# Earlier load of the per-layer-embedding gate weight, and its norm-gain fold moved to the Scalar engine in the expert stage

A Trainium2 kernel in raw Bass, reviewed for correctness before it was run.

## The reference

~~~python
import jax
import jax.numpy as jnp
from jax import lax
import numpy as np
D_MODEL = 1024
BATCH = 1
SEQ = 1024
DEPTH = 1
PLE_DIM = 256
GDN_HEADS = 4
GDN_HEAD_DIM = 128
GDN_WIDTH = GDN_HEADS * GDN_HEAD_DIM
GDN_CONV = 4
GDN_CHUNK = 64
SB_HEADS = 8
SB_HEAD_DIM = 64
SB_WIDTH = SB_HEADS * SB_HEAD_DIM
SB_BLOCK = 128
D_MIX = GDN_WIDTH + SB_WIDTH
IN_COLS = 4 * GDN_WIDTH + 2 * GDN_HEADS + 3 * SB_WIDTH
N_GROUPS = 8
EXPERTS_PER_GROUP = 8
N_EXPERTS = N_GROUPS * EXPERTS_PER_GROUP
TOP_K = 2
D_EXPERT = D_MODEL // 4
MOE_BLOCK = 128
EPS = 1e-6
kernel_name = 'hybrid_gdn_stickbreak_hmoe_block'
def rms_norm(x, w):
    xf = x.astype(jnp.float32)
    y = xf * lax.rsqrt(jnp.mean(xf * xf, axis=-1, keepdims=True) + EPS)
    return (y * w.astype(jnp.float32)).astype(x.dtype)
def l2_normalize(x):
    return x * lax.rsqrt(jnp.sum(x * x, axis=-1, keepdims=True) + EPS)
def causal_depthwise_conv_silu(u, w):
    k_width, channels = w.shape
    y = lax.conv_general_dilated(
        u, w[:, None, :].astype(u.dtype), window_strides=(1,),
        padding=[(k_width - 1, 0)], dimension_numbers=('NWC', 'WIO', 'NWC'),
        feature_group_count=channels)
    return jax.nn.silu(y)
def gated_deltanet(qkv, z, b, a, conv_w, a_log, dt_bias, norm_w):
    bsz, seq, _ = qkv.shape
    H, Dh, C = GDN_HEADS, GDN_HEAD_DIM, GDN_CHUNK
    n_chunks = seq // C
    qkv = causal_depthwise_conv_silu(qkv, conv_w).astype(jnp.float32)
    q, k, v = jnp.split(qkv, 3, axis=-1)
    q = l2_normalize(q.reshape(bsz, seq, H, Dh)) * (Dh ** -0.5)
    k = l2_normalize(k.reshape(bsz, seq, H, Dh))
    v = v.reshape(bsz, seq, H, Dh)
    beta = jax.nn.sigmoid(b.astype(jnp.float32))
    g = -jnp.exp(a_log.astype(jnp.float32)) * jax.nn.softplus(
        a.astype(jnp.float32) + dt_bias.astype(jnp.float32))
    def to_chunks(t):
        t = t.reshape((bsz, n_chunks, C, H) + t.shape[3:])
        return jnp.moveaxis(t, 3, 1)
    q, k, v, beta, g = (to_chunks(t) for t in (q, k, v, beta, g))
    gc = jnp.cumsum(g, axis=-1)
    incl = jnp.tril(jnp.ones((C, C), dtype=bool))
    strict = jnp.tril(jnp.ones((C, C), dtype=bool), k=-1)
    decay = jnp.exp(jnp.where(incl, gc[..., :, None] - gc[..., None, :], -jnp.inf))
    kk = jnp.einsum('bhnid,bhnjd->bhnij', k, k)
    lower = jnp.where(strict, beta[..., None] * kk * decay, 0.0)
    eye = jnp.eye(C, dtype=jnp.float32)
    rhs = jnp.concatenate([v * beta[..., None], k * (beta * jnp.exp(gc))[..., None]], axis=-1)
    sol = lax.linalg.triangular_solve(lower + eye, rhs, left_side=True, lower=True,
                                      unit_diagonal=True)
    u, w = sol[..., :Dh], sol[..., Dh:]
    qk = jnp.einsum('bhnid,bhnjd->bhnij', q, k) * decay
    xs = tuple(jnp.moveaxis(t, 2, 0) for t in (q, k, u, w, gc, qk))
    def chunk_step(state, inp):
        q_c, k_c, u_c, w_c, gc_c, qk_c = inp
        v_new = u_c - jnp.einsum('bhck,bhkv->bhcv', w_c, state)
        o_c = (jnp.einsum('bhck,bhkv->bhcv', q_c * jnp.exp(gc_c)[..., None], state)
               + jnp.einsum('bhcs,bhsv->bhcv', qk_c, v_new))
        g_last = gc_c[..., -1:]
        state = (state * jnp.exp(g_last)[..., None]
                 + jnp.einsum('bhck,bhcv->bhkv', k_c * jnp.exp(g_last - gc_c)[..., None], v_new))
        return state, o_c
    state0 = jnp.zeros((bsz, H, Dh, Dh), jnp.float32)
    _, o = lax.scan(chunk_step, state0, xs)
    o = jnp.transpose(o, (1, 0, 3, 2, 4)).reshape(bsz, seq, H, Dh)
    zf = z.astype(jnp.float32).reshape(bsz, seq, H, Dh)
    o = rms_norm(o, norm_w) * jax.nn.silu(zf)
    return o.reshape(bsz, seq, GDN_WIDTH)
def stick_breaking_attention(q, k, v):
    bsz, seq, _ = q.shape
    H, Dh = SB_HEADS, SB_HEAD_DIM
    def heads(t):
        return t.astype(jnp.float32).reshape(bsz, seq, H, Dh).transpose(0, 2, 1, 3)
    qh = heads(q) * (Dh ** -0.5)
    kh = heads(k)
    vh = heads(v)
    outs = []
    for blk in range(seq // SB_BLOCK):
        start, end = blk * SB_BLOCK, (blk + 1) * SB_BLOCK
        logits = jnp.einsum('bhtd,bhsd->bhts', qh[:, :, start:end], kh[:, :, :end])
        causal = jnp.arange(end)[None, :] < (start + jnp.arange(SB_BLOCK))[:, None]
        log_remain = jnp.where(causal, jax.nn.log_sigmoid(-logits), 0.0)
        log_after = lax.cumsum(log_remain, axis=3, reverse=True) - log_remain
        weights = jnp.where(causal, jnp.exp(jax.nn.log_sigmoid(logits) + log_after), 0.0)
        outs.append(jnp.einsum('bhts,bhsd->bhtd', weights, vh[:, :, :end]))
    o = jnp.concatenate(outs, axis=2)
    return o.transpose(0, 2, 1, 3)
def hierarchical_moe(h, w_rg, b_rg, w_re, b_re, w_gate, w_up, w_down):
    bsz, seq, d = h.shape
    n_tok = bsz * seq
    ht = h.reshape(n_tok, d)
    hf = ht.astype(jnp.float32)
    group_prob = jax.nn.softmax(hf @ w_rg.astype(jnp.float32) + b_rg.astype(jnp.float32), axis=-1)
    group_w, group_idx = lax.top_k(group_prob, 1)
    expert_logits = (hf @ w_re.astype(jnp.float32) + b_re.astype(jnp.float32)).reshape(
        n_tok, N_GROUPS, EXPERTS_PER_GROUP)
    in_group = jnp.take_along_axis(expert_logits, group_idx[:, :, None], axis=1)[:, 0]
    expert_prob = jax.nn.softmax(in_group, axis=-1)
    expert_w, expert_idx = lax.top_k(expert_prob, TOP_K)
    expert_w = expert_w / jnp.sum(expert_w, axis=-1, keepdims=True)
    gate = group_w * expert_w
    expert_id = group_idx * EXPERTS_PER_GROUP + expert_idx
    n_assign = n_tok * TOP_K
    eid = expert_id.reshape(n_assign)
    tok = jnp.repeat(jnp.arange(n_tok, dtype=jnp.int32), TOP_K)
    wts = gate.reshape(n_assign)
    order = jnp.argsort(eid)
    eid_s, tok_s, wts_s = eid[order], tok[order], wts[order]
    counts = jnp.bincount(eid, length=N_EXPERTS)
    starts = jnp.cumsum(counts) - counts
    padded = (counts + MOE_BLOCK - 1) // MOE_BLOCK * MOE_BLOCK
    padded_end = jnp.cumsum(padded)
    padded_start = padded_end - padded
    dest = padded_start[eid_s] + (jnp.arange(n_assign) - starts[eid_s])
    n_blocks = (n_assign + MOE_BLOCK - 1) // MOE_BLOCK + N_EXPERTS
    n_rows = n_blocks * MOE_BLOCK
    buf = jnp.zeros((n_rows, d), ht.dtype).at[dest].set(ht[tok_s])
    block_expert = jnp.minimum(
        jnp.searchsorted(padded_end, jnp.arange(n_blocks) * MOE_BLOCK, side='right'),
        N_EXPERTS - 1)
    def expert_block(args):
        xb, e = args
        hidden = jax.nn.silu(xb @ w_gate[e]) * (xb @ w_up[e])
        return hidden @ w_down[e]
    y_buf = lax.map(expert_block, (buf.reshape(n_blocks, MOE_BLOCK, d), block_expert))
    y_buf = y_buf.reshape(n_rows, d)
    out = jnp.zeros((n_tok, d), jnp.float32).at[tok_s].add(
        y_buf[dest].astype(jnp.float32) * wts_s[:, None])
    return out.reshape(bsz, seq, d).astype(h.dtype)
def setup_inputs(seed: int = 0) -> dict:
    key = jax.random.key(seed)
    ks = jax.random.split(key, 22)
    f32 = jnp.float32
    def normal(k, shape, scale):
        return jax.random.normal(k, shape, f32) * scale
    def gain(k, shape):
        return 1.0 + 0.02 * jax.random.normal(k, shape, f32)
    return {
        'x': normal(ks[0], (BATCH, SEQ, D_MODEL), 1.0),
        'p': normal(ks[1], (DEPTH, BATCH, SEQ, PLE_DIM), 1.0),
        'ln_mix': gain(ks[2], (DEPTH, D_MODEL)),
        'w_in': normal(ks[3], (DEPTH, D_MODEL, IN_COLS), D_MODEL ** -0.5),
        'conv_w': normal(ks[4], (DEPTH, GDN_CONV, 3 * GDN_WIDTH), GDN_CONV ** -0.5),
        'a_log': jnp.log(jax.random.uniform(ks[5], (DEPTH, GDN_HEADS), f32, 1.0, 16.0)),
        'dt_bias': normal(ks[6], (DEPTH, GDN_HEADS), 0.1),
        'gdn_norm_w': gain(ks[7], (DEPTH, GDN_HEAD_DIM)),
        'sb_norm_w': gain(ks[8], (DEPTH, SB_HEAD_DIM)),
        'w_out': normal(ks[9], (DEPTH, D_MIX, D_MODEL), D_MIX ** -0.5),
        'ln_moe': gain(ks[10], (DEPTH, D_MODEL)),
        'w_router_group': normal(ks[11], (DEPTH, D_MODEL, N_GROUPS), D_MODEL ** -0.5),
        'b_router_group': normal(ks[12], (DEPTH, N_GROUPS), 0.01),
        'w_router_expert': normal(ks[13], (DEPTH, D_MODEL, N_EXPERTS), D_MODEL ** -0.5),
        'b_router_expert': normal(ks[14], (DEPTH, N_EXPERTS), 0.01),
        'w_expert_gate': normal(ks[15], (DEPTH, N_EXPERTS, D_MODEL, D_EXPERT), D_MODEL ** -0.5),
        'w_expert_up': normal(ks[16], (DEPTH, N_EXPERTS, D_MODEL, D_EXPERT), D_MODEL ** -0.5),
        'w_expert_down': normal(ks[17], (DEPTH, N_EXPERTS, D_EXPERT, D_MODEL), D_EXPERT ** -0.5),
        'ln_ple': gain(ks[18], (DEPTH, D_MODEL)),
        'w_ple_gate': normal(ks[19], (DEPTH, D_MODEL, D_MODEL), D_MODEL ** -0.5),
        'w_ple_proj': normal(ks[20], (DEPTH, PLE_DIM, D_MODEL), PLE_DIM ** -0.5),
        'ln_final': gain(ks[21], (D_MODEL,)),
    }
def reference(x, p, ln_mix, w_in, conv_w, a_log, dt_bias, gdn_norm_w, sb_norm_w, w_out,
              ln_moe, w_router_group, b_router_group, w_router_expert, b_router_expert,
              w_expert_gate, w_expert_up, w_expert_down, ln_ple, w_ple_gate, w_ple_proj,
              ln_final):
    bsz, seq, _ = x.shape
    splits = np.cumsum([3 * GDN_WIDTH, GDN_WIDTH, GDN_HEADS, GDN_HEADS, SB_WIDTH, SB_WIDTH]).tolist()
    for i in range(DEPTH):
        h = rms_norm(x, ln_mix[i])
        proj = jnp.einsum('bsd,dc->bsc', h, w_in[i])
        gdn_qkv, gdn_z, gdn_b, gdn_a, sb_q, sb_k, sb_v = jnp.split(proj, splits, axis=-1)
        gdn_out = gated_deltanet(gdn_qkv, gdn_z, gdn_b, gdn_a, conv_w[i], a_log[i],
                                 dt_bias[i], gdn_norm_w[i])
        sb_out = rms_norm(stick_breaking_attention(sb_q, sb_k, sb_v), sb_norm_w[i])
        sb_out = sb_out.reshape(bsz, seq, SB_WIDTH)
        mixed = jnp.concatenate([gdn_out.astype(x.dtype), sb_out.astype(x.dtype)], axis=-1)
        x = x + jnp.einsum('bsc,cd->bsd', mixed, w_out[i])
        x = x + hierarchical_moe(rms_norm(x, ln_moe[i]), w_router_group[i], b_router_group[i],
                                 w_router_expert[i], b_router_expert[i], w_expert_gate[i],
                                 w_expert_up[i], w_expert_down[i])
        hp = rms_norm(x, ln_ple[i])
        ple_gate = jax.nn.sigmoid(jnp.einsum('bsd,de->bse', hp, w_ple_gate[i]).astype(jnp.float32))
        ple = jnp.einsum('bsp,pd->bsd', p[i], w_ple_proj[i]).astype(jnp.float32)
        x = x + (ple_gate * ple).astype(x.dtype)
    return rms_norm(x, ln_final)
_drawn_inputs = setup_inputs
def setup_inputs(seed=0):
    import zlib
    import numpy as np
    out = dict(_drawn_inputs(seed))
    spreads = {}
    factors = {'a_log': 5.089,
     'dt_bias': 8.0,
     'gdn_norm_w': 5.471,
     'sb_norm_w': 3.176,
     'ln_moe': 3.077,
     'b_router_group': 6.598,
     'b_router_expert': 6.183,
     'ln_ple': 8.0,
     'ln_final': 2.748}
    for name, (base, spread) in spreads.items():
        noise = np.random.default_rng([zlib.crc32(name.encode()), seed]).standard_normal(out[name].shape)
        drawn = base * np.exp(spread * noise) if base else spread * noise
        out[name] = jnp.asarray(drawn.astype(out[name].dtype))
    for name, factor in factors.items():
        out[name] = (out[name] * factor).astype(out[name].dtype)
    return out
~~~

## The kernel before

This version passed the check below.

Parts that the change does not touch are left out, as marked.

~~~python
import numpy as np
import concourse.bass as bass
from concourse import mybir
from contextlib import ExitStack
F32 = mybir.dt.float32
BF16 = mybir.dt.bfloat16
I32 = mybir.dt.int32
U32 = mybir.dt.uint32
ALU = mybir.AluOpType
ACT = mybir.ActivationFunctionType
AX = mybir.AxisListType
ds = bass.ds
P = 128
SEQ, D = 1024, 1024
NT = SEQ // P
KT = D // P
GH, GD, CONV = 4, 128, 4
GW = GH * GD
SH, SD = 8, 64
SW = SH * SD
C_Z = 3 * GW
C_BA = C_Z + GW
C_SQ = C_BA + 2 * GH
C_SV = C_SQ + 2 * SW
IN_COLS = C_SV + SW
NQK = 2 * GH
NQKV = 3 * GH
NSQK = 2 * SW // P
TH = NT * GH
NG, EPG, NE, DE, PLE = 8, 8, 64, 256, 256
EPS = 1e-6
LEVELS = 7
def shape_constants():
    i = np.arange(P)
    row, col = i[:, None], i[None, :]
    consts = {
        "c_ident": np.eye(P, dtype=np.float32),
# ... lines 38 to 47 left out
def stage_norm_and_project(nc, A, S):
# ... lines 49 to 53 left out
    with ExitStack() as ctx:
        sb = lambda n, s, d=F32: ctx.enter_context(nc.sbuf_tensor(n, s, d))
        pb = lambda n, s, d=F32: ctx.enter_context(nc.psum_tensor(n, s, d))
        sems = []
        def sem(n):
            sems.append(nc.alloc_semaphore(n))
# ... lines 60 to 76 left out
        with nc.Block() as block:
# ... lines 78 to 103 left out
            def _(dve):
# ... lines 105 to 107 left out
                for t in range(NT + 1):
                    if t < NT:
                        dve.wait_ge(rs_done, t + 1)
                        if t >= 2:
                            dve.wait_ge(tr_done, t - 1)
                        dve.tensor_scalar(xn[:, t % 2, :], x_sb[:, t, :], rsx[:, t:t + 1], None, ALU.mult).then_inc(xn_done, 1)
                    if t >= 1:
                        u = t - 1
# ... lines 116 to 142 left out
        NCT = NQKV + NSQK
# ... lines 144 to 154 left out
        with nc.Block() as block:
# ... lines 156 to 238 left out
            def _(act):
# ... lines 240 to 242 left out
                def conv_and_silu(ct, s, nth):
                    act.wait_ge(ch_done, ct + 1)
                    act.wait_ge(conv_done, ct + 1)
                    act.activation(u_sb[:, s, CONV - 1:], ps[s], ACT.Copy).then_inc(ch_copied, 1)
                    act.wait_ge(conv_done, ct + 3)
                    act.wait_ge(y_stored[s], nth * 16 + 16)
# ... lines 249 to 259 left out
                with act.Fori(0, NSQK // 2) as j:
                    for s in range(2):
                        act.wait_ge(ch_done, 2 * j + NQKV + s + 1)
                        act.wait_ge(y_stored[s], (j + NQKV // 2) * 16 + 16)
                        act.activation(y_sb[:, s], ps[s], ACT.Copy).then_inc(ch_copied, 1)
                for n in range(2):
                    for t in range(NT):
                        act.wait_ge(tok_done, n * NT + t + 1)
                        out, f = (z_sb, ACT.Silu) if n == 0 else (v_sb, ACT.Copy)
                        act.activation(out[:, t, :], psk[t % 2][:], f).then_inc(tok_read, 1)
            @block.vector
            def _(dve):
# ... lines 272 to 276 left out
                with dve.Fori(0, NQKV // 2) as j:
                    for s in range(2):
# ... lines 279 to 281 left out
                        dve.tensor_scalar(cacc[:], u_sb[:, s, CONV - 1:], taps[:, CONV - 1, ds(ct, 1)],
                                          None, ALU.mult).then_inc(conv_step, 1)
                        for i in range(CONV - 1):
                            dve.wait_ge(conv_step, ct * (CONV - 1) + (i + 1))
# ... lines 286 to 293 left out
def stage_gates(nc, A, S):
# ... lines 295 to 297 left out
    with ExitStack() as ctx:
        sb = lambda n, s, d=F32: ctx.enter_context(nc.sbuf_tensor(n, s, d))
        pb = lambda n, s, d=F32: ctx.enter_context(nc.psum_tensor(n, s, d))
        sem = lambda n: ctx.enter_context(nc.semaphore(n))
# ... lines 302 to 326 left out
        VPRE = 17
        with nc.Block() as block:
# ... lines 329 to 334 left out
            def _(act):
                act.wait_ge(hp_in, 32)
                act.activation(rate[:], hp[:, 0, :], ACT.Exp).then_inc(a_step, 1)
                act.wait_ge(v_step, 2)
                act.activation(y[:], mag[:], ACT.Exp, scale=-1.0).then_inc(a_step, 1)
                act.wait_ge(v_step, 3)
                act.activation(lu[:], u[:], ACT.Ln).then_inc(a_step, 1)
# ... lines 342 to 356 left out
            def _(dve):
# ... lines 358 to 366 left out
                dve.wait_ge(a_step, 2)
                link(dve.tensor_scalar(u[:], y[:], 1.0, None, ALU.add))
                link(dve.tensor_scalar(rt[:], ssq_sb[:], EPS, None, ALU.add))
                link(dve.tensor_scalar(um[:], u[:], -1.0, 1e-30, ALU.add, ALU.max))
                link(dve.reciprocal(um[:], um[:]))
# ... lines 372 to 381 left out
                link(dve.reciprocal(rt[:], rt[:]))
                dve.tensor_scalar(th(r_q), rt[:, :, 0:GH], GD ** -0.5, None, ALU.mult)
                dve.tensor_copy(th(r_k), rt[:, :, GH:NQK])
                link(dve.scalar_tensor_tensor(th(nb_k), beta[:], -1.0, rt[:, :, GH:NQK], ALU.mult, ALU.mult))
# ... lines 386 to 402 left out
                for c in range(NT + 1):
                    if c < NT:
# ... lines 405 to 410 left out
                        dve.wait_ge(diff_done, 2 * c + 1)
                        dve.tensor_scalar(dec[:, c % 2], dec[:, c % 2], 0.0, None, ALU.min).then_inc(diff_done, 1)
                    if c >= 1:
                        matrices(c - 1)
# ... lines 415 to 440 left out
STRIPS = [(t, c0, min(c0 + 512, (t + 1) * P)) for t in range(NT) for c0 in ((512, 0) if t >= 4 else (0,))]
NS = len(STRIPS)
def stage_mixers(nc, A, S):
# ... lines 444 to 450 left out
    with ExitStack() as ctx:
        sb = lambda n, s, d=F32: ctx.enter_context(nc.sbuf_tensor(n, s, d))
        pb = lambda n, s, d=F32: ctx.enter_context(nc.psum_tensor(n, s, d))
        sem = lambda n: ctx.enter_context(nc.semaphore(n))
        gst = sb("gst", [P, 2, NQKV, P])
        LT, X, XT, Y = (sb(n, [P, GH, P]) for n in ("LT", "X", "XT", "Y"))
        QKT, vb, kd, qe, ke, R, VN = (sb(n, [P, GH, P]) for n in ("QKT", "vb", "kd", "qe", "ke", "Rr", "VN"))
        St, Sg = sb("St", [P, GH, P]), sb("Sg", [P, GH, P])
        GA, GB, GC = (pb(n, [P, GH, P]) for n in ("GA", "GB", "GC"))
# ... lines 460 to 467 left out
        LB = [pb(f"LB{i}", [P, 512]) for i in range(2)]
        TB = [pb(f"TB{i}", [P, 512]) for i in range(2)]
        OB = pb("OB", [P, NT, SD])
# ... lines 471 to 483 left out
        STEPS = NS + 3
        LV = LEVELS - 1
# ... lines 486 to 492 left out
        with nc.Block() as block:
# ... lines 494 to 623 left out
            def _(act):
                flat = lambda x: x[:].rearrange("p h n -> p (h n)")
                def breaks(i, k):
# ... lines 627 to 629 left out
                    act.wait_ge(w_done, i * NS + (k + 1))
                    act.activation(rem[:, k % 2, 0:n], LB[k % 2][:, 0:n], ACT.Sigmoid, scale=-SD ** -0.5)
                    act.activation(brk[:, k % 2, 0:n], LB[k % 2][:, 0:n], ACT.Sigmoid, scale=SD ** -0.5).then_inc(sig_done, 1)
                def evacuate(i, k):
                    t, c0, c1 = STRIPS[k]
                    n = c1 - c0
                    act.wait_ge(tr_done, i * NS + (k + 4))
                    act.wait_ge(pv_done, i * NS + (k + 1))
                    act.activation(wT[:, k % 2, 0:n], TB[k % 2][:, 0:n], ACT.Copy).then_inc(ev_done, 1)
                def delta(piece, i):
                    if piece[0] == "y":
                        n = int(piece[1])
                        act.wait_ge(y_done, i * LV + n)
                        if n == 1:
                            act.wait_ge(ds_done, i + 1)
                        act.activation(flat(Y), flat(GA), ACT.Copy).then_inc(Y_ok, 1)
                    elif piece == "vn":
                        act.wait_ge(vn_done, i + 1)
                        act.activation(flat(VN), flat(GC), ACT.Copy).then_inc(VN_ok, 1)
                    elif piece == "ods":
                        act.wait_ge(o_done, i + 1)
                        act.activation(mx[:, ds(i, 1), 0:GW].rearrange("p a n -> p (a n)"), flat(GB), ACT.Copy).then_inc(O_ok, 1)
                act.sem_inc(sig_done, 2)
                act.sem_inc(ev_done, 2)
                act.sem_inc(at_done, 1)
                act.sem_inc(O_ok, 1)
                def body(j, s, i):
# ... lines 657 to 665 left out
                    act.wait_ge(pv_done, i * NS + (NS + 2))
                    act.activation(mx[:, :, ds(i * SD + GW, SD)], OB[:], ACT.Copy).then_inc(at_done, 1)
                both(body, act)
            @block.vector
# ... lines 670 to 768 left out
CAP = 64
FAR = float(1 << 20)
# ... lines 771 to 776 left out
def stage_output_projection(nc, A, S):
    ident, mx, lg_sb = (S[n] for n in ("ident", "mx", "lg_sb"))
    NR = NG + NE
# ... lines 780 to 782 left out
    with ExitStack() as ctx:
        sb = lambda n, s, d=F32: ctx.enter_context(nc.sbuf_tensor(n, s, d))
        pb = lambda n, s, d=F32: ctx.enter_context(nc.psum_tensor(n, s, d))
        sem = lambda n: ctx.enter_context(nc.semaphore(n))
# ... lines 787 to 791 left out
        b_r = sb("b_r", [P, NR])
        ln_row = sb("ln_row", [P, D])
        nh = sb("o_nh", [P, GH + SH])
        m_sb = sb("m_sb", [P, 2, D])
        msq = sb("msq", [P, D])
        mss = sb("mss", [P, 2, GH + SH])
        mT = sb("mT", [P, 2, KT, P])
        hss = sb("hss", [P, 2])
        hsq = sb("hsq", [P, D])
        h_sb = sb("h_sb", [P, 2, D])
        hT = sb("hT4", [P, KT, P])
        p_m = pb("p_m", [P, KT, P])
        p_h = pb("p_h", [P, KT, P])
        p_x = pb("p_x", [P, 2, 512])
        p_r = pb("p_r", [P, NR])
        wo_in, nw_in, small_in, wo_ok, const_ok = sem("wo_in"), sem("nw_in"), sem("r_in"), sem("wo_ok"), sem("o_const")
        msq_ok, ms_sum, ms_step, ms_ok, m_step, m_ok = (sem(n) for n in ("msq_ok", "ms_sum", "ms_step", "ms_ok", "m_step", "m_ok"))
        mtr_done, mT_ok, mm_done, x_ok, hs_ok, hp_step, hr_ok, h_ok = (sem(n) for n in (
            "mtr_done", "mT_ok", "mm_done", "x1_ok", "hs_ok", "hp_step", "hr_ok", "h_ok"))
        htr_done, hT_ok, r_done, lg_ok = (sem(n) for n in ("htr_done", "hT4_ok", "r_done", "lg_ok"))
        x_in, z_in = [sem("o_x_in0"), sem("o_x_in1")], [sem("z_in0"), sem("z_in1")]
        passed = sem("o_passed")
        h_out = [sem("h_out0"), sem("h_out1")]
        with nc.Block() as block:
            @block.sync
            def _(sp):
                def load_rows(t, s):
                    sp.dma_start(x_sb[:, s], x_v[:, ds(t, 1), :].rearrange("p a d -> p (a d)")).then_inc(x_in[s], 16)
                    sp.dma_start(z_sb[:, s], z_v[:, ds(t, 1), :].rearrange("p a n -> p (a n)")).then_inc(z_in[s], 16)
                load_rows(0, 0)
                load_rows(1, 1)
                gv = A["gdn_norm_w"][0].rearrange("(q k) -> q k", k=KT)
                sv = A["sb_norm_w"][0].rearrange("(q k) -> q k", k=KT)
                ng, nq = GD // KT, SD // KT
                for r in range(GH):
                    sp.dma_start(nw[r * ng:(r + 1) * ng, :], gv).then_inc(nw_in, 16)
                for r in range(SH):
                    sp.dma_start(nw[P // 2 + r * nq:P // 2 + (r + 1) * nq, :], sv).then_inc(nw_in, 16)
                sp.dma_start(w_o[:], A["w_out"][0].rearrange("(p k) c -> p k c", k=KT)).then_inc(wo_in, 16)
                sp.dma_start(w_r[:, :, 0:NG], A["w_router_group"][0].rearrange("(p k) c -> p k c", k=KT)).then_inc(small_in, 16)
                sp.dma_start(w_r[:, :, NG:NR], A["w_router_expert"][0].rearrange("(p k) c -> p k c", k=KT)).then_inc(small_in, 16)
                sp.dma_start(b_r[:, 0:NG], A["b_router_group"][0:1, :].to_broadcast([P, NG])).then_inc(small_in, 16)
                sp.dma_start(b_r[:, NG:NR], A["b_router_expert"][0:1, :].to_broadcast([P, NE])).then_inc(small_in, 16)
                sp.dma_start(ln_row[:], A["ln_moe"][0:1, :].to_broadcast([P, D])).then_inc(small_in, 16)
                sp.sem_inc(h_out[0], 16)
                sp.sem_inc(h_out[1], 16)
                def store_h(t, s):
                    sp.wait_ge(h_ok, t + 1)
                    sp.dma_start(h_v[:, ds(t, 1), :].rearrange("p a d -> p (a d)"), h_sb[:, s]).then_inc(h_out[s], 16)
                with sp.Fori(0, NT // 2 - 1) as j:
                    for s in range(2):
                        sp.wait_ge(x_ok, 2 * j + s + 1)
                        load_rows(2 * j + s + 2, s)
                        store_h(2 * j + s, s)
                for s in range(2):
                    store_h(NT - 2 + s, s)
                for s in range(2):
                    sp.wait_ge(h_out[s], 16 * (NT // 2 + 1))
            @block.gpsimd
            def _(pool):
                pool.memset(nh[:], -0.5).then_inc(const_ok, 1)
                pool.wait_ge(const_ok, 1)
                def heads_rms(t, s):
                    pool.wait_ge(ms_sum, t + 1)
                    pool.sem_inc(passed, 1)
                    pool.tensor_scalar(mss[:, s, 0:GH], mss[:, s, 0:GH], 1.0 / GD, EPS, ALU.mult, ALU.add)
                    pool.tensor_scalar(mss[:, s, GH:], mss[:, s, GH:], 1.0 / SD, EPS, ALU.mult, ALU.add).then_inc(ms_step, 1)
                    pool.wait_ge(ms_step, t + 1)
                    pool.tensor_tensor(mss[:, s], mss[:, s], nh[:], ALU.pow).then_inc(ms_ok, 1)
                def row_rms(t, s):
                    pool.wait_ge(hs_ok, t + 1)
                    pool.sem_inc(passed, 1)
                    pool.tensor_scalar(hss[:, s:s + 1], hss[:, s:s + 1], 1.0 / D, EPS, ALU.mult, ALU.add).then_inc(hp_step, 1)
                    pool.wait_ge(hp_step, t + 1)
                    pool.tensor_tensor(hss[:, s:s + 1], hss[:, s:s + 1], nh[:, 0:1], ALU.pow).then_inc(hr_ok, 1)
                def step(t, s, half_t, first, last):
                    if not last:
                        heads_rms(t + 1, 1 - s)
                    row_rms(t, s)
# ... lines 871 to 873 left out
            def _(act):
# ... lines 875 to 880 left out
                def mixed_copy(t, s):
                    act.wait_ge(mtr_done, t + 1)
                    act.activation(mT[:, s].rearrange("p k n -> p (k n)"), p_m[:].rearrange("p k n -> p (k n)"), ACT.Copy).then_inc(mT_ok, 1)
                def h_squares(t, s):
                    act.wait_ge(x_ok, t + 1)
# ... lines 886 to 890 left out
                def h_copy(t):
                    act.wait_ge(htr_done, t + 1)
                    act.activation(hT[:].rearrange("p k n -> p (k n)"), p_h[:].rearrange("p k n -> p (k n)"), ACT.Copy).then_inc(hT_ok, 1)
                def step(t, s, half_t, first, last):
                    if not last:
# ... lines 896 to 906 left out
            def _(dve):
                dve.wait_ge(nw_in, 16 * (GH + SH))
                dve.wait_ge(wo_in, 16)
                for k in range(KT):
                    last = dve.tensor_scalar(w_o[:, k, :], w_o[:, k, :], nw[:, k:k + 1], None, ALU.mult)
                last.then_inc(wo_ok, 1)
                def norm_mixed(t, s, n, nth):
# ... lines 914 to 916 left out
                    dve.wait_ge(ms_ok, t + 1)
                    if nth is not None:
                        dve.wait_ge(mtr_done, nth)
                    g, a = m_sb[:, s, 0:GW], m_sb[:, s, GW:]
# ... lines 921 to 942 left out
                dve.wait_ge(small_in, 80)
                norm_mixed(0, 0, 0, None)
                norm_mixed(1, 1, 0, None)
                add_to_x(0, 0, 0)
                norm_h(0, 0, 0)
# ... lines 948 to 1005 left out
def stage_route(nc, A, S):
    lg, gates, onehot, rank, npass = (S[n] for n in ("lg_sb", "gates", "onehot", "rank", "npass"))
    with ExitStack() as ctx:
        sb = lambda n, s, d=F32: ctx.enter_context(nc.sbuf_tensor(n, s, d))
        pb = lambda n, s, d=F32: ctx.enter_context(nc.psum_tensor(n, s, d))
        sem = lambda n: ctx.enter_context(nc.semaphore(n))
# ... lines 1012 to 1026 left out
        with nc.Block() as block:
# ... lines 1028 to 1043 left out
            def _(dve):
# ... lines 1045 to 1070 left out
                for k in range(2):
                    link(dve.scalar_tensor_tensor(idx[:, k, :], gi[:], float(EPG), idx[:, k, :], ALU.mult, ALU.add))
                    link(dve.tensor_scalar(idx[:, k, :], idx[:, k, :], float(NG * EPG + EPG), None, ALU.add))
                    link(dve.tensor_tensor(onehot[:, k], i64[:].unsqueeze(1).to_broadcast([P, NT, NE]),
                                           idx[:, k, :].unsqueeze(2).to_broadcast([P, NT, NE]), ALU.is_equal))
# ... lines 1076 to 1078 left out
                link(dve.tensor_reduce(gs[:], ge[:], AX.X, ALU.add))
                link(dve.tensor_scalar(den[:], e2[:], 1.0, None, ALU.add))
                link(dve.tensor_tensor(den[:], den[:], gs[:], ALU.mult))
                link(dve.reciprocal(gates[:, 0, :], den[:]))
                link(dve.tensor_tensor(gates[:, 1, :], gates[:, 0, :], e2[:], ALU.mult))
                dve.wait_ge(pe_ok, 1)
                link(dve.tensor_reduce(cmax[:], ps_cnt[:], AX.X, ALU.max))
                link(dve.tensor_scalar(big[:, 0, 0:2, :].rearrange("p a b -> p (a b)"), i64[:, 0:SEQ // CAP], float(CAP), None, ALU.mult))
                link(dve.tensor_tensor(big[:, 1, 0:2, :].rearrange("p a b -> p (a b)"), big[:, 0, 0:2, :].rearrange("p a b -> p (a b)"),
                                       cmax[:].to_broadcast([P, SEQ // CAP]), ALU.is_lt))
# ... lines 1089 to 1096 left out
                pe.wait_ge(g_ok, 5)
                for t in range(NT):
                    pe.matmul(ps_rank[:, t, :], before[:], hot[:, t, :], start=True, stop=t == 0)
                    for u in range(t):
                        pe.matmul(ps_rank[:, t, :], ones[:], hot[:, u, :], start=False, stop=u == t - 1)
                for t in range(NT):
                    last = pe.matmul(ps_cnt[:], ones[:], hot[:, t, :], start=t == 0, stop=t == NT - 1)
                last.then_inc(pe_ok, 1)
E2, HOT = 14, 25
def stage_experts(nc, A, S):
    onehot, rank, npass, ident = S["onehot"], S["rank"], S["npass"], S["ident"]
    h_d, y_d = S["h_d"], S["y_d"]
    R = 4
    wg = A["w_expert_gate"][0].rearrange("e (p k) f -> e p k f", k=KT)
    wu = A["w_expert_up"][0].rearrange("e (p k) f -> e p k f", k=KT)
    wdn = A["w_expert_down"][0].rearrange("e (p c) d -> e p c d", c=2)
    with ExitStack() as ctx:
        sb = lambda n, s, d=F32: ctx.enter_context(nc.sbuf_tensor(n, s, d))
        pb = lambda n, s, d=F32: ctx.enter_context(nc.psum_tensor(n, s, d))
        sem = lambda n: ctx.enter_context(nc.semaphore(n))
        lnp = sb("lnp", [P, KT])
        w_g = S["w_g"]
        w_gu = sb("w_gu", [P, R, 2, KT, DE])
        w_d = sb("w_d", [P, R, 2, D])
        slot_id = sb("slot_id", [P, P])
        choice = sb("choice", [P, 2, NT, 2])
        val = sb("val", [P, 2, 2, NT, NE])
        at_slot = sb("at_slot", [P, 2, NT, P])
        half_id = sb("half_id", [P, 1])
        empty = sb("empty", [P, 2, NE])
        tabf = sb("tabf", [P, 2, NE])
        tab = sb("tab", [P, 2, NE + 1], I32)
        token_at = sb("token_at", [CAP, 2], I32)
        row_at = sb("row_at", [P, 2], I32)
        pair = sb("pair", [P, CAP])
        xg = sb("xg", [CAP, 2, D])
        xT = sb("xT", [P, 2, KT, CAP])
        hs = sb("hs", [P, 2 * DE])
        sg = sb("sg", [P, 2, CAP])
        hT = sb("hTe", [P, 2, CAP])
        ys = sb("ys", [P, 2, 512])
        p_tab = pb("p_tab", [P, 2, NE])
        p_x = pb("pe_x", [P, KT, CAP])
        p_gu = pb("pe_gu", [P, 2 * DE])
        p_h = pb("pe_h", [P, 4, CAP])
        p_y = pb("pe_y", [P, 512])
        gu_in = [sem(f"gu_in{i}") for i in range(R)]
        dn_in = [sem(f"dn_in{i}") for i in range(R)]
        xg_in = [sem("xg_in0"), sem("xg_in1")]
        y_out = [sem("y_out0"), sem("y_out1")]
        pset, vset, token_ok, row_ok = sem("e_pset"), sem("e_vset"), sem("token_ok"), sem("row_ok")
        passed = sem("e_passed")
        ple_in = sem("ple_in")
        hot_ok, tab_pe, tab_step, tab_ok = sem("hot_ok"), sem("tab_pe"), sem("tab_step"), sem("tab_ok")
        xt_done, xT_ok, gu_done, hs_ok, ht_done, sg_ok, hT_ok, y_done, ys_ok = (sem(n) for n in (
            "xt_done", "xT_ok", "gu_done", "ehs_ok", "ht_done", "sg_ok", "hTe_ok", "y_done", "ys_ok"))
        NX = NE + 1
        TS = 3
        def passes(e, before_experts, body):
            n = e.value_load(npass[0:1, 0:1], min_val=1, max_val=SEQ // CAP)
            with e.Fori(0, n) as b:
                before_experts(b)
                with e.Fori(0, NE // R) as j:
                    for r in range(R):
                        body(b, j, r, j * R + r, b * NE + j * R + r)
            return n
        with nc.Block() as block:
            @block.sync
            def _(sp):
                def body(b, j, r, x, n):
                    sp.wait_ge(gu_done, n + 1)
                    sp.dma_start(w_gu[:, r, 0], wg[ds(x, 1)].rearrange("a p k f -> p (a k) f")).then_inc(gu_in[r], 16)
                    sp.dma_start(w_gu[:, r, 1], wu[ds(x, 1)].rearrange("a p k f -> p (a k) f")).then_inc(gu_in[r], 16)
                    sp.wait_ge(y_done, n + 1)
                    sp.dma_start(w_d[:, r], wdn[ds(x, 1)].rearrange("a p c d -> p (a c) d")).then_inc(dn_in[r], 16)
                passes(sp, lambda b: None, body)
                sp.dma_start(w_g[:], A["w_ple_gate"][0].rearrange("(p k) c -> p k c", k=KT)).then_inc(ple_in, 16)
                sp.dma_start(lnp[:], A["ln_ple"][0].rearrange("(p k) -> p k", k=KT)).then_inc(ple_in, 16)
            @block.gpsimd
            def _(pool):
                pool.iota(slot_id[:].rearrange("p (a n) -> p a n", a=2), pattern=[[0, 2], [1, CAP]], base=0, channel_multiplier=0,
                          allow_small_or_imprecise_dtypes=True).then_inc(pset, 1)
                for k in range(2):
                    pool.iota(choice[:, 0, :, k], pattern=[[2 * P, NT]], base=k + 1, channel_multiplier=2,
                              allow_small_or_imprecise_dtypes=True).then_inc(pset, 1)
                    pool.iota(choice[:, 1, :, k], pattern=[[P, NT]], base=1, channel_multiplier=1,
                              allow_small_or_imprecise_dtypes=True).then_inc(pset, 1)
                pool.memset(pair[:], 0.0).then_inc(pset, 1)
                pool.memset(half_id[:], 1.0).then_inc(pset, 1)
                pool.memset(tab[:, :, NE:], int(FAR)).then_inc(pset, 1)
                pool.memset(xg[:], 0.0).then_inc(pset, 1)
                pool.memset(row_at[:], int(FAR)).then_inc(pset, 1)
                pool.memset(ys[:], 0.0).then_inc(pset, 1)
                pool.wait_ge(pset, 11)
                pool.affine_select(out=pair[:], in_=pair[:], compare_op=ALU.not_equal, fill=1.0, base=0,
                                   pattern=[[-1, CAP]], channel_multiplier=1).then_inc(pset, 1)
                pool.affine_select(out=half_id[:], in_=half_id[:], compare_op=ALU.is_ge, fill=0.0, base=-CAP,
                                   pattern=[[0, 1]], channel_multiplier=1).then_inc(pset, 1)
# ... lines 1195 to 1197 left out
                for s in range(2):
                    pool.indirect_dma_start(out=y_d, out_offset=bass.IndirectOffsetOnAxis(ap=row_at[:, s:s + 1].bitcast(U32), axis=0),
                                            in_=ys[:, s, :], in_offset=None,
                                            bounds_check=4 * SEQ - 1, oob_is_err=False).then_inc(y_out[s], 16)
                def gather(b, x, s, n):
# ... lines 1203 to 1206 left out
                    pool.sem_inc(passed, 1)
                    pool.indirect_dma_start(out=xg[:, s, :], out_offset=None, in_=h_d,
                                            in_offset=bass.IndirectOffsetOnAxis(ap=token_at[:, s:s + 1].bitcast(U32), axis=0),
                                            bounds_check=SEQ - 1, oob_is_err=False).then_inc(xg_in[s], 16)
                def scatter(x, s, n, nth):
# ... lines 1212 to 1217 left out
                    pool.indirect_dma_start(out=y_d, out_offset=bass.IndirectOffsetOnAxis(ap=row_at[:, s:s + 1].bitcast(U32), axis=0),
                                            in_=ys[:, s, :], in_offset=None,
                                            bounds_check=4 * SEQ - 1, oob_is_err=False).then_inc(y_out[s], 16)
                def before(b):
# ... lines 1222 to 1262 left out
                        for c in range(2):
                            last = pe.matmul(p_h[:, 2 * a + c, :], hs[:, a * DE + c:(a + 1) * DE:2], pair[:], start=True, stop=True)
                    last.then_inc(ht_done, 1)
                    pe.wait_ge(dn_in[r], (b * (NE // R) + j) * 16 + 16)
                    pe.wait_ge(hT_ok, n + 2)
                    pe.wait_ge(ys_ok, n + 1)
                    for c in range(2):
                        for h in range(2):
                            last = pe.matmul(p_y[h * CAP:(h + 1) * CAP, :], hT[:, c, :], w_d[:, r, c, h * 512:(h + 1) * 512],
                                             start=c == 0, stop=c == 1)
                    last.then_inc(y_done, 1)
                pe.sem_inc(xt_done, 2)
                pe.sem_inc(ht_done, 1)
                pe.sem_inc(gu_done, R)
                pe.sem_inc(y_done, R)
                pe.wait_ge(pset, 14)
                passes(pe, before, body)
            @block.scalar
            def _(act):
                act.sem_inc(hs_ok, 1)
                def body(b, j, r, x, n):
                    act.wait_ge(gu_done, n + R + 1)
                    act.wait_ge(ht_done, n + 1)
                    act.activation(hs[:], p_gu[:], ACT.Copy).then_inc(hs_ok, 1)
                    act.wait_ge(ht_done, n + 2)
                    act.activation(sg[:], p_h[:, 0:2, :], ACT.Silu).then_inc(sg_ok, 1)
                passes(act, lambda b: None, body)
            @block.vector
            def _(dve):
                dve.sem_inc(xT_ok, 1)
                dve.sem_inc(hT_ok, 1)
                dve.sem_inc(ys_ok, 1)
                dve.wait_ge(pset, 14)
                for k in range(2):
                    for a in range(2):
                        dve.tensor_tensor(val[:, k, a], onehot[:, k], choice[:, a, :, k].unsqueeze(2).to_broadcast([P, NT, NE]),
                                          ALU.mult).then_inc(vset, 1)
                dve.wait_ge(vset, 4)
                def take(n, s):
                    dve.wait_ge(xt_done, n + 3)
                    dve.tensor_copy(xT[:, s], p_x[:]).then_inc(xT_ok, 1)
                def before(b):
# ... lines 1305 to 1308 left out
                    dve.wait_ge(hot_ok, b + 1)
                    dve.tensor_scalar(rank[:], rank[:], -float(CAP), None, ALU.add).then_inc(tab_step, 1)
                    dve.wait_ge(tab_pe, b + 1)
                    dve.tensor_scalar(empty[:], p_tab[:], 0.0, FAR, ALU.is_equal, ALU.mult).then_inc(tab_step, 1)
                    dve.tensor_scalar(tabf[:, 0], p_tab[:, 0], -1.0, 2.0, ALU.add, ALU.mult).then_inc(tab_step, 1)
                    dve.wait_ge(tab_step, b * 6 + 3)
                    dve.tensor_scalar(tabf[:, 0], tabf[:, 0], half_id[:], None, ALU.add).then_inc(tab_step, 1)
                    dve.tensor_scalar(tabf[:, 1], p_tab[:, 1], -1.0, None, ALU.add).then_inc(tab_step, 1)
                    dve.wait_ge(tab_step, b * 6 + 5)
                    dve.tensor_tensor(tabf[:], tabf[:], empty[:], ALU.add).then_inc(tab_step, 1)
                    dve.wait_ge(tab_step, b * 6 + 6)
                    dve.wait_ge(y_out[0], b * (NE // 2) * 16 + 16)
                    dve.wait_ge(y_out[1], b * (NE // 2) * 16 + 16)
                    dve.tensor_copy(tab[:, :, 0:NE], tabf[:]).then_inc(tab_ok, 1)
                    take(b * NX, 0)
                def body(b, j, r, x, n):
                    take(b * NX + j * R + (r + 1), (r + 1) % 2)
                    dve.wait_ge(sg_ok, n + 1)
                    dve.wait_ge(y_done, n + R)
                    dve.tensor_tensor(hT[:], sg[:], p_h[:, 2:4, :], ALU.mult).then_inc(hT_ok, 1)
                    dve.wait_ge(y_done, n + R + 1)
                    dve.wait_ge(y_out[r % 2], (b * (NE // 2) + j * (R // 2) + r // 2) * 16 + 16)
                    dve.tensor_copy(ys[:, r % 2], p_y[:]).then_inc(ys_ok, 1)
                passes(dve, before, body)
                dve.wait_ge(ple_in, 32)
                for k in range(KT):
                    dve.tensor_scalar(w_g[:, k, :], w_g[:, k, :], lnp[:, k:k + 1], None, ALU.mult)
def stage_per_layer_embedding(nc, A, S):
    ident, x_sb, gates, w_g = (S[n] for n in ("ident", "mx", "gates", "w_g"))
    y_v = S["y_d"].rearrange("(t p k h) n -> p t (k h n)", p=P, k=2, h=2)
    out_v = A["out"][0].rearrange("(t p) d -> p t d", p=P)
    p_v = A["p"][0, 0].rearrange("(t p) c -> p t c", p=P)
    PT = PLE // P
    with ExitStack() as ctx:
        sb = lambda n, s, d=F32: ctx.enter_context(nc.sbuf_tensor(n, s, d))
        pb = lambda n, s, d=F32: ctx.enter_context(nc.psum_tensor(n, s, d))
        sem = lambda n: ctx.enter_context(nc.semaphore(n))
        w_p = sb("w_p", [P, PT, D])
        lnf = sb("lnf", [P, D])
        nh = sb("f_nh", [P, 1])
        p_sb = sb("p_sb", [P, 2, PLE])
        pT = sb("pT", [P, 2, PT, P])
        y_sb = sb("y_sb7", [P, 2, 2, D])
        sq = sb("f_sq", [P, D])
        ss = sb("f_ss", [P, 2, 2])
        xn = sb("f_xn", [P, 2, D])
        xT = sb("f_xT", [P, 2, KT, P])
# ... lines 1356 to 1370 left out
        with nc.Block() as block:
# ... lines 1372 to 1415 left out
            def _(act):
                def before(t, s, first):
# ... lines 1418 to 1422 left out
                    act.wait_ge(pt_done, t + 1)
                    act.activation(pT[:, s].rearrange("p k n -> p (k n)"), p_p[:].rearrange("p k n -> p (k n)"), ACT.Copy).then_inc(pT_ok, 1)
                    act.wait_ge(xt_done, t + 1)
                    act.activation(xT[:, s].rearrange("p k n -> p (k n)"), p_x[:].rearrange("p k n -> p (k n)"), ACT.Copy).then_inc(xT_ok, 1)
                def after(t, s, first):
                    act.wait_ge(g_done, t + 1)
# ... lines 1429 to 1446 left out
            def _(dve):
                def combine(t, s, nth):
# ... lines 1449 to 1453 left out
                    if not (isinstance(t, int) and t < 2):
                        dve.wait_ge(xt_done, t - 1)
                    dve.tensor_scalar(xn[:, s], xrow(t), ss[:, s, 0:1], None, ALU.mult).then_inc(xn_ok, 1)
                def embed(t, s):
                    dve.wait_ge(gt_ok, t + 1)
# ... lines 1459 to 1481 left out
            def _(pe):
# ... lines 1483 to 1495 left out
                def gate(t, s, half):
                    c = slice(half * 512, half * 512 + 512)
                    for k in range(KT):
                        last = pe.matmul(p_g[:, c], xT[:, s, k, :], w_g[:, k, c], start=k == 0, stop=k == KT - 1)
                    if half:
                        last.then_inc(g_done, 1)
# ... lines 1502 to 1522 left out
def build_program(nc, A):
    dram = lambda n, s: nc.dram_tensor(n, s, F32, kind="Internal").ap()
    S = {"qkv_d": dram("qkv_d", [3 * GW, SEQ]), "sqk_d": dram("sqk_d", [2 * SW, SEQ]), "z_d": dram("z_d", [SEQ, GW]),
         "h_d": dram("h_d", [SEQ, D]), "y_d": dram("y_d", [4 * SEQ, D // 2])}
    with ExitStack() as whole:
        def keep(stack, name, shape, dtype=F32):
            S[name] = stack.enter_context(nc.sbuf_tensor(name, shape, dtype))
        keep(whole, "ident", [P, P])
        keep(whole, "mx", [P, NT, D])
        with ExitStack() as mixing:
            keep(mixing, "v_sb", [P, NT, SW])
            keep(mixing, "ba_sb", [P, NT, 2 * GH])
            keep(mixing, "ssq_sb", [P, NT, NQK])
            stage_norm_and_project(nc, A, S)
            for name in ("decay_qk", "decay_kk", "row_q", "row_k"):
                keep(mixing, name, [P, TH, P])
            keep(mixing, "beta", [P, NT, GH])
            keep(mixing, "col_kd", [P, TH])
            keep(mixing, "col_last", [P, TH])
            keep(mixing, "masks", [P, LEVELS, 2, P], I32)
            stage_gates(nc, A, S)
            stage_mixers(nc, A, S)
        keep(whole, "gates", [P, 2, NT])
        keep(whole, "w_g", [P, KT, D])
        with ExitStack() as moe:
            keep(moe, "onehot", [P, 2, NT, NE])
            keep(moe, "rank", [P, 2, NT])
            keep(moe, "npass", [P, 1], I32)
            keep(moe, "lg_sb", [P, NT, NG + NE])
            stage_output_projection(nc, A, S)
            stage_route(nc, A, S)
            stage_experts(nc, A, S)
        stage_per_layer_embedding(nc, A, S)
def kernel(**inputs):
    import concourse.bacc as bacc
    from concourse.bass_utils import run_bass_kernel_spmd
    nc = bacc.Bacc("TRN2", target_bir_lowering=False, num_devices=1)
    arrays, A = {}, {}
    for name, a in {**inputs, **shape_constants()}.items():
        a = np.ascontiguousarray(a)
        arrays[f"in_{name}"] = a
        A[name] = nc.dram_tensor(f"in_{name}", a.shape, mybir.dt.from_np(a.dtype), kind="ExternalInput").ap()
    A["out"] = nc.dram_tensor("out_0", (1, SEQ, D), F32, kind="ExternalOutput").ap()
    build_program(nc, A)
    r = run_bass_kernel_spmd(nc, [arrays], core_ids=[0])
    return r.results[0]["out_0"]
~~~

## The change

The change takes the load of `w_ple_gate` and `ln_ple` off the tail of the expert stage. The sync queue now issues both loads during the output projection, into `w_g` and `lnp`, which live to the end of the program. The multiplication of `w_g` by the gain moves from the Vector engine, after the expert passes, to the Scalar engine before them, where that engine would otherwise wait for the first expert. The last stage then finds its gate weight ready as soon as the experts finish.

~~~diff
--- before.py
+++ after.py
@@ -808,8 +808,9 @@
         msq_ok, ms_sum, ms_step, ms_ok, m_step, m_ok = (sem(n) for n in ("msq_ok", "ms_sum", "ms_step", "ms_ok", "m_step", "m_ok"))
         mtr_done, mT_ok, mm_done, x_ok, hs_ok, hp_step, hr_ok, h_ok = (sem(n) for n in (
             "mtr_done", "mT_ok", "mm_done", "x1_ok", "hs_ok", "hp_step", "hr_ok", "h_ok"))
         htr_done, hT_ok, r_done, lg_ok = (sem(n) for n in ("htr_done", "hT4_ok", "r_done", "lg_ok"))
+        ple_in = sem("ple_in")
         x_in, z_in = [sem("o_x_in0"), sem("o_x_in1")], [sem("z_in0"), sem("z_in1")]
         passed = sem("o_passed")
         h_out = [sem("h_out0"), sem("h_out1")]
         with nc.Block() as block:
@@ -832,8 +833,10 @@
                 sp.dma_start(w_r[:, :, NG:NR], A["w_router_expert"][0].rearrange("(p k) c -> p k c", k=KT)).then_inc(small_in, 16)
                 sp.dma_start(b_r[:, 0:NG], A["b_router_group"][0:1, :].to_broadcast([P, NG])).then_inc(small_in, 16)
                 sp.dma_start(b_r[:, NG:NR], A["b_router_expert"][0:1, :].to_broadcast([P, NE])).then_inc(small_in, 16)
                 sp.dma_start(ln_row[:], A["ln_moe"][0:1, :].to_broadcast([P, D])).then_inc(small_in, 16)
+                sp.dma_start(S["w_g"][:], A["w_ple_gate"][0].rearrange("(p k) c -> p k c", k=KT)).then_inc(ple_in, 16)
+                sp.dma_start(S["lnp"][:], A["ln_ple"][0].rearrange("(p k) -> p k", k=KT)).then_inc(ple_in, 16)
                 sp.sem_inc(h_out[0], 16)
                 sp.sem_inc(h_out[1], 16)
                 def store_h(t, s):
                     sp.wait_ge(h_ok, t + 1)
@@ -846,8 +849,9 @@
                 for s in range(2):
                     store_h(NT - 2 + s, s)
                 for s in range(2):
                     sp.wait_ge(h_out[s], 16 * (NT // 2 + 1))
+                sp.wait_ge(ple_in, 32)
             @block.gpsimd
             def _(pool):
                 pool.memset(nh[:], -0.5).then_inc(const_ok, 1)
                 pool.wait_ge(const_ok, 1)
@@ -1113,10 +1117,9 @@
     with ExitStack() as ctx:
         sb = lambda n, s, d=F32: ctx.enter_context(nc.sbuf_tensor(n, s, d))
         pb = lambda n, s, d=F32: ctx.enter_context(nc.psum_tensor(n, s, d))
         sem = lambda n: ctx.enter_context(nc.semaphore(n))
-        lnp = sb("lnp", [P, KT])
-        w_g = S["w_g"]
+        w_g, lnp = S["w_g"], S["lnp"]
         w_gu = sb("w_gu", [P, R, 2, KT, DE])
         w_d = sb("w_d", [P, R, 2, D])
         slot_id = sb("slot_id", [P, P])
         choice = sb("choice", [P, 2, NT, 2])
@@ -1145,9 +1148,8 @@
         xg_in = [sem("xg_in0"), sem("xg_in1")]
         y_out = [sem("y_out0"), sem("y_out1")]
         pset, vset, token_ok, row_ok = sem("e_pset"), sem("e_vset"), sem("token_ok"), sem("row_ok")
         passed = sem("e_passed")
-        ple_in = sem("ple_in")
         hot_ok, tab_pe, tab_step, tab_ok = sem("hot_ok"), sem("tab_pe"), sem("tab_step"), sem("tab_ok")
         xt_done, xT_ok, gu_done, hs_ok, ht_done, sg_ok, hT_ok, y_done, ys_ok = (sem(n) for n in (
             "xt_done", "xT_ok", "gu_done", "ehs_ok", "ht_done", "sg_ok", "hTe_ok", "y_done", "ys_ok"))
         NX = NE + 1
@@ -1169,10 +1171,8 @@
                     sp.dma_start(w_gu[:, r, 1], wu[ds(x, 1)].rearrange("a p k f -> p (a k) f")).then_inc(gu_in[r], 16)
                     sp.wait_ge(y_done, n + 1)
                     sp.dma_start(w_d[:, r], wdn[ds(x, 1)].rearrange("a p c d -> p (a c) d")).then_inc(dn_in[r], 16)
                 passes(sp, lambda b: None, body)
-                sp.dma_start(w_g[:], A["w_ple_gate"][0].rearrange("(p k) c -> p k c", k=KT)).then_inc(ple_in, 16)
-                sp.dma_start(lnp[:], A["ln_ple"][0].rearrange("(p k) -> p k", k=KT)).then_inc(ple_in, 16)
             @block.gpsimd
             def _(pool):
                 pool.iota(slot_id[:].rearrange("p (a n) -> p a n", a=2), pattern=[[0, 2], [1, CAP]], base=0, channel_multiplier=0,
                           allow_small_or_imprecise_dtypes=True).then_inc(pset, 1)
@@ -1279,8 +1279,10 @@
                 passes(pe, before, body)
             @block.scalar
             def _(act):
                 act.sem_inc(hs_ok, 1)
+                for k in range(KT):
+                    act.activation(w_g[:, k, :], w_g[:, k, :], ACT.Copy, scale=lnp[:, k:k + 1])
                 def body(b, j, r, x, n):
                     act.wait_ge(gu_done, n + R + 1)
                     act.wait_ge(ht_done, n + 1)
                     act.activation(hs[:], p_gu[:], ACT.Copy).then_inc(hs_ok, 1)
@@ -1329,11 +1331,8 @@
                     dve.wait_ge(y_done, n + R + 1)
                     dve.wait_ge(y_out[r % 2], (b * (NE // 2) + j * (R // 2) + r // 2) * 16 + 16)
                     dve.tensor_copy(ys[:, r % 2], p_y[:]).then_inc(ys_ok, 1)
                 passes(dve, before, body)
-                dve.wait_ge(ple_in, 32)
-                for k in range(KT):
-                    dve.tensor_scalar(w_g[:, k, :], w_g[:, k, :], lnp[:, k:k + 1], None, ALU.mult)
 def stage_per_layer_embedding(nc, A, S):
     ident, x_sb, gates, w_g = (S[n] for n in ("ident", "mx", "gates", "w_g"))
     y_v = S["y_d"].rearrange("(t p k h) n -> p t (k h n)", p=P, k=2, h=2)
     out_v = A["out"][0].rearrange("(t p) d -> p t d", p=P)
@@ -1543,8 +1542,9 @@
             stage_gates(nc, A, S)
             stage_mixers(nc, A, S)
         keep(whole, "gates", [P, 2, NT])
         keep(whole, "w_g", [P, KT, D])
+        keep(whole, "lnp", [P, KT])
         with ExitStack() as moe:
             keep(moe, "onehot", [P, 2, NT, NE])
             keep(moe, "rank", [P, 2, NT])
             keep(moe, "npass", [P, 1], I32)
~~~

## The check

The check is the build for the chip, then a run in the instruction-level simulator with its race detector on. The run must end, and the outputs must be finite and agree with the reference within bounds. The ways it can end:

A. it passes
B. a data race: two accesses to the same memory (SBUF, PSUM or DRAM) that nothing orders, a PSUM bank conflict among them
C. a semaphore race: a wait that different increments can meet, or an increment or clear that is not ordered with a wait and can change what the wait sees
D. deadlock or hang: instructions wait on each other for ever, whether the build finds the cycle, the simulator stops, or the run times out
E. NaN or inf turns up in an output or on the way
F. wrong values: finite, but they differ from the reference by more than the check allows
G. a read of memory that was never written or still holds another tile's data, or an access out of bounds
H. the build refuses the kernel: no space, an operand or instruction that the hardware rules do not allow, or a check of the builder such as low-precision accumulation
I. the chip stops the program with an error

## The review, before the run

**Load to fold ordering.** Two DMAs write `w_g` and `lnp`, each with `.then_inc(ple_in, 16)`. The only wait is `sp.wait_ge(ple_in, 32)`, the last instruction of SP in the output-projection block. Since 2 × 16 = 32, the wait passes only when both have landed in full; no partial count satisfies it. The fold runs two blocks later, after the routing block. The same route already orders `h_d`: SP waits on `h_out` at block end, and the pool gathers from `h_d` in the expert block. Closed.

**Fold to use.** The eight activations carry no increment. The old Vector fold carried none either, and it was the last work of its block with PE reading `w_g` in the next stage. The block end therefore already stood between unsignalled engine work and its reader. On ACT the fold comes even earlier in the block, in front of the whole pass loop.

**Other accesses to `w_g` and `lnp`.** In the expert block, SP's two loads and the Vector loop are both removed, so ACT is the only user. The visible routing code does not name either tensor. Each activation is in place on its own `k` slice, so no activation reads another's output. The fold sits outside `passes`, so it runs once whatever `npass` is.

**Memory under `w_g` when the load moves earlier.** The tensor was already allocated before the output projection, on space freed when `mixing` closed. Its first write now comes right after the mixer block. `w_o`, `x_sb` and the other tiles of that stage are likewise loaded into freed mixing space at the same point, so the same block boundary protects them. The visible mixer code gives no DMA that outlives its block, though part of that stage is hidden.

**Semaphores.** `ple_in` is created in the output projection and removed from the experts, so its name is not doubled. No loop increments it. Dropping DVE's `ple_in` wait removes nothing the expert pipeline depended on. `act.sem_inc(hs_ok, 1)` still precedes everything on ACT, and the fold waits on nothing, so it cannot block the pass loop.

**Space.** `lnp` is 32 bytes per partition. The expert stage holds the same tensors as before: about 72.6 KB kept, 98.3 KB in `w_gu` and `w_d`, and 38.3 KB in the rest. That is roughly 209.2 KB against about 212,800 bytes usable. The output projection stays near 156 KiB, and the last stage grows by only 32 bytes. `keep(whole, "lnp", ...)` comes before the stage that names `S["lnp"]`.

**Shapes.** The load patterns `(p k) c -> p k c` and `(p k) -> p k` are unchanged, so row `p * KT + k` of the weight still meets gain element `[p, k]`. The scale `lnp[:, k:k + 1]` is a `[P, 1]` fp32 operand.

**Numerics and legality, the least trusted place.** `ACT.Copy` with a tensor scale appears in no other visible line; visible Copies use the default scale. The Trainium skill, "ScalarE: Activation LUTs", says an activation takes scale as an immediate or a per-partition pointer and applies it in fp32 before the function. "ScalarE activation tables" notes special operand handling for Copy, which leaves a small chance of refusal or of an ignored scale. An ignored scale would show plainly, since `ln_ple` is near 8. Applied, the product is the same fp32 multiply as the old `tensor_scalar`, with zero bias. Copy is a filler function present in every table set, so the later Silu is undisturbed.

**SP queue.** The extra 4 MiB load sits ahead of the loop's `load_rows`. That can delay rows but creates no cycle, because nothing on the path to `x_ok` or `h_ok` waits for `ple_in`.

Chances: A 92%, B 2%, C 1%, D 1%, E 0.5%, F 1%, G 0.5%, H 1.5%, I 0.5%.

Forecast: A

## The result

The version passed the check.

## Which parts matter

Each of these was run through the same check:

- the change without its part at lines 836 to 850 (from `sp.sem_inc(h_out[0], 16)`) of the kernel before: read memory that it had not written, or went out of bounds ("RuntimeError: Attempt to read data for sbuf tensor w_g (id: 79) accessed memory that's potentially conflicting with /   - v_sb (line 1525, ")
- the change without its part at lines 1149 to 1174 (from `ple_in = sem("ple_in")`) of the kernel before: gave wrong values ("output 0 (1, 1024, 1024): relative error 5.749e-02 (under 2e-2 is asked for); farthest at (0, 989, 202): 1.1836588382720947 for -0.036676421761512756")

## Why

**The load reaches memory before the fold reads it.** In the output-projection block, SP issues two DMAs that each end in `.then_inc(ple_in, 16)`. Its last instruction there is `sp.wait_ge(ple_in, 32)`. Two loads of 16 make exactly 32, so no partial landing of one or both can meet the wait. The fold is in the expert block, after the routing block. ACT has no wait of its own for `ple_in`; it relies on SP's wait plus the ends of the blocks in between. `h_d` takes the same route: SP waits on `h_out`, and Pool gathers from `h_d` in the expert block.

**A load is needed before the fold.** The run without the part at lines 836 to 850 has neither the two loads nor SP's wait. It stopped with "Attempt to read data for sbuf tensor w_g (id: 79) accessed memory that's potentially conflicting with", and the tensor named is `v_sb`. Part of `w_g` (32 KiB per partition, against 16 KiB for `v_sb`) therefore lies over `v_sb` from the closed `mixing` stack, and the fold meets those old bytes if nothing has been loaded. It also means that the earlier load writes over memory the mixing stages used. What separates the two is the end of the mixer block, the boundary that already protects `w_o` and the other tiles of that stage.

**Nothing shown writes `w_g` after the fold.** The change deletes both loads at the end of the expert stage's SP queue. The run without that deletion (lines 1149 to 1174) gave wrong values, with a relative error of 5.749e-02 against 2e-2. The code explains it. SP reloads the raw weight after `passes`, ACT has already folded before its own `passes`, and the Vector fold that used to follow the reload is gone. The last stage then multiplies by a weight without its gain, and `ln_ple` is near 8.

**The scale is applied.** That same run shows that an unfolded `w_g` fails the bound. Since the full change passes, `act.activation(w_g[:, k, :], w_g[:, k, :], ACT.Copy, scale=lnp[:, k:k + 1])` must apply its scale in the simulator. The gains spread by only about 2% around 8, so the pass says little about whether each partition got its own value.

**The fold runs once, before use.** It stands outside `passes`, so `npass` does not repeat it. Inside the pass loop it would apply the gain again on each further trip (not run). Each `k` reads and writes only its own slice. PE reads `w_g` in the next stage, across a block end, as it did after the old Vector fold, which carried no increment either.

**No new cycle.** `ple_in` is waited on once, by SP, after all stores. Nothing that leads to `x_ok` or `h_ok` waits for it, and the fold waits for no semaphore.

**What is not settled.** The first run removes loads and wait together, so it does not show that the wait alone is necessary. Dropping only `sp.wait_ge(ple_in, 32)` was not run. In the second run the reload had no wait behind it and the result reported was wrong values, so that run does not settle what a block end does with a DMA still in flight. The speed gain is not shown.

## On a chip

The fold has no semaphore increment of its own. ACT's later activations carry `hs_ok` and `sg_ok`, but no wait names the fold, so on a chip PE's reads of `w_g` depend on ACT finishing its instructions in order or on the block end waiting for ACT to finish its work. The Trainium skill's page "PSUM — Partial Sum Buffer" says that an increment on a trailing nop is no completion signal whereas a drain waits for the engine to go idle. The text of the block end is not shown, so what it waits for on a chip is not settled here.

## The review in hindsight

The forecast was right. The deciding step was following the new dependency across blocks: "Since 2 × 16 = 32, the wait passes only when both have landed in full", joined to the `h_d` precedent for the block boundary.

Its second support was a precedent. The old Vector fold had no increment of its own and was read by PE in the next stage, across the same block end, in a version that passed.

"In the expert block, SP's two loads and the Vector loop are both removed, so ACT is the only user" is tested by the second run as far as the two loads go. The review did not add what a surviving load would do, namely undo the fold. The remark that an ignored scale "would show plainly" is borne out, because an unfolded weight misses the bound.

The review placed the least trust in the Copy with a tensor scale. That was reasonable, as no other visible line uses that form. It also reasoned that `w_g` lies on space freed by `mixing`, and the first run's message names `v_sb`. No real flaw changed the result.

## What to carry to other kernels

When a load and an in-place scaling move to an earlier stage, check at least that the load's full count is awaited before the scaling, that the old load is gone, that the scaling runs once, that the scaling is ordered before its reader, and that earlier users of the memory have finished before the load. A leftover load after an in-place scaling silently restores the raw data and can show up as wrong values. A tensor placed on space freed by an earlier stage must be loaded before its first read, or the read meets the old tensor's bytes.
